# A change to a kernel

A Trainium2 kernel in raw Bass. Each change is traced through the code before it is run; then its result is given, and at the end why.

## The inputs

From the reference program:

~~~python
D_MODEL = 1024
BATCH = 1
SEQ = 256
DEPTH = 2
N_MIXERS = 2
RET_QK_DIM = 256
RET_HEADS = D_MODEL // RET_QK_DIM
RET_V_DIM = 2 * RET_QK_DIM
RET_QK = RET_HEADS * RET_QK_DIM
RET_V = RET_HEADS * RET_V_DIM
RET_CHUNK = 128
ROPE_BASE = 10000.0
DILATED_PAIRS = ((128, 1), (512, 4), (2048, 16))
ATT_GROUPS = 3
ATT_HEAD_DIM = 64
ATT_HEADS = D_MODEL // ATT_HEAD_DIM
ATT_GROUP_W = ATT_HEADS * ATT_HEAD_DIM
BAND_BLOCK = 128
NUM_BUCKETS = 32
MAX_DISTANCE = 2048
D_FF = ((8 * D_MODEL + 3 * 256 - 1) // (3 * 256)) * 256
DEEPNORM_ALPHA = (2 * DEPTH) ** 0.25
DEEPNORM_BETA = (8 * DEPTH) ** -0.25
LN_EPS = 1e-5
GN_EPS = 1e-5
D_MIX = D_MODEL
ATT_HEADS_2 = 8
ATT_HD = 64
D_ATT = ATT_HEADS_2 * ATT_HD
D_CONV = 256
CONV_GROUPS = 4
CONV_K = 31
D_RNN = 256
RNN_BLOCKS = 4
RNN_BD = D_RNN // RNN_BLOCKS
RNN_CONV_K = 4
RG_C = 8.0
Q_BLOCK = 128
EPS = 1e-6
Q0, Q1 = 0, D_ATT
K0, K1 = Q1, Q1 + D_ATT
V0, V1 = K1, K1 + D_ATT
F0, F1 = V1, V1 + ATT_HEADS_2
R0, R1 = C1, C1 + D_RNN
def setup_inputs(seed=0):
    out = dict(first_inputs(seed))
    for name, value in second_inputs(seed + 1).items():
        if name != "x":
            out[name + "_2"] = value
    return out
def setup_inputs(seed=0):
    import zlib
    import numpy as np
    out = dict(_drawn_inputs(seed))
    spreads = {}
    factors = {'rel_bias': 2.99,
     'norm1_g_2': 4.299,
     'conv_dw_b_2': 11.632,
     'conv_ln_g_2': 42.876,
     'conv_ln_b_2': 44.051,
     'rg_conv_b_2': 2.8,
     'rg_b_r_2': 24.07,
     'rg_b_i_2': 8.0,
     'norm2_g_2': 29.693,
     'final_g_2': 35.296}
    for name, (base, spread) in spreads.items():
        noise = np.random.default_rng([zlib.crc32(name.encode()), seed]).standard_normal(out[name].shape)
        drawn = base * np.exp(spread * noise) if base else spread * noise
        out[name] = __import__('jax').numpy.asarray(drawn.astype(out[name].dtype))
    for name, factor in factors.items():
        out[name] = (out[name] * factor).astype(out[name].dtype)
    return out
~~~

## The kernel

This version passes the check below. Parts that the changes do not touch are left out, as marked.

~~~python
from contextlib import ExitStack
import numpy as np
import concourse.bass as bass
from concourse import mybir
F32 = mybir.dt.float32
F32R = mybir.dt.float32r
U32 = mybir.dt.uint32
ACT = mybir.ActivationFunctionType
ALU = mybir.AluOpType
AX = mybir.AxisListType.X
P = 128
T = 256
D = 1024
DB = D // P
TILE = 1024
NC_T = T // P
RH, RQ, RV = 4, 256, 512
# ... lines 18 to 20 left out
G3, AH, HD = 3, 16, 64
# ... lines 22 to 32 left out
LOWEST = -3.0e38
RET0 = 0
RET_V, RET_G, RET_O = 16, 32, 48
FFN_TILES = 6 * FU
ATT_TILES = 80
B2_TILES = 21 + 8 + 16 + 128 + 128
U_PICK, U_FREE = 56, 64
U_STEPS = 64
START = {"ret": 0, "ffn0": 64, "att": 64 + FFN_TILES, "ffn1": 64 + FFN_TILES + ATT_TILES}
# ... lines 42 to 53 left out
NATT = G3 * 384 + G3 * AH
# ... lines 55 to 58 left out
def build(nc, stream, x_in, consts, ret_c, att_c, vecs, rg_w, keys, scratch, out):
    with ExitStack() as ctx:
        def sb(name, cols, dt=F32):
            return ctx.enter_context(nc.sbuf_tensor(name, [P, *cols], dt))
        def sem(name):
            return ctx.enter_context(nc.semaphore(name))
        arena = sb("arena", [32768])
        xT = sb("xT", [DB, T])
        xh, xl = sb("xh", [DB, T], F32R), sb("xl", [DB, T], F32R)
        raw = sb("raw", [4, TILE])
        wh = [sb(f"wh{i}", [DB, P], F32R) for i in range(2)]
        wl = [sb(f"wl{i}", [DB, P], F32R) for i in range(2)]
# ... lines 71 to 79 left out
        ps = ctx.enter_context(nc.psum_tensor("ps", [P, 8, 512], F32))
        ps_a, ps_t, ps_x = ps[:, 0:4, :], ps[:, 4:6, :], ps[:, 6:8, :]
        acc = ps_a.rearrange("p a (b t) -> p (a b) t", b=2)
        def ar(off, *shape):
            n = int(np.prod(shape))
            v = arena[:, off:off + n]
            if len(shape) == 2:
                v = v.rearrange("p (a b) -> p a b", a=shape[0])
            elif len(shape) == 3:
                v = v.rearrange("p (a b c) -> p a b c", a=shape[0], b=shape[1])
            elif len(shape) == 4:
                v = v.rearrange("p (a b c d) -> p a b c d", a=shape[0], b=shape[1], c=shape[2])
            return v
        ident, ones = cst[:, C_ID:C_ID + P], cst[:, C_ONE:C_ONE + P]
        flip, tri = cst[:, C_J:C_J + P], cst[:, C_MASK:C_MASK + P]
        iota, iota16 = cst[:, C_IOTA:C_IOTA + P], cst[:, C_I16:C_I16 + 16]
        mix, sq, yn = ar(0, DB, T), ar(2048, DB, T), ar(4096, DB, T)
        rows = ar(0, NC_T, 2, 512)
        pair_x, pair_sq = ar(4096, 4, T), ar(5120, 4, T)
        std, rstd = ar(6144, T), ar(6400, T)
        vT = ar(7168, 2, T)
        x_rows = ar(8192, NC_T, D)
        rc = ar(8192, NRET)
        qk, vt, sg = ar(12288, 16, T), ar(16384, NC_T, RH * RV), ar(20480, RVB, T)
        ry, rt = ar(24576, RVB, T), ar(28672, 2, 512)
        sd, rsq = ar(29696, 2, 384), ar(30720, 4, T)
        rstat = ar(10880, 2, 2, T)
        fg, fu, fm = ar(8192, 2, 512), ar(9216, 2, 512), ar(10240, 2, 512)
# ... lines 108 to 116 stand in the diff
        fz = ar(11264, 6, T)
        ca, cg = ar(12800, 2, T), ar(13312, 2, T)
        cpad, cy = ar(13824, 2, T + 32), ar(14400, 2, T)
        xrp, xc = ar(14912, 2, T + 4), ar(15440, 2, T)
        gg, rr, ri = ar(15952, 2, T), ar(16464, 2, T), ar(16976, 2, T)
        la, aa, th, mu, bt, hs = (ar(17488 + 512 * i, 2, T) for i in range(6))
        csq, cstd = ar(20560, 2, T), ar(21072, 2, T)
        spw = ar(0, 8, 4)
        bd = ar(21632, 2, 2, P)
        p2, p2T, o2 = ar(22144, 2, 384), ar(22912, 384), ar(23296, DB, T)
        st2 = ar(25344, 2, 8)
        pq, pk = ar(8192, 16, T), ar(12288, 2, H2, P)
        sc = ar(28672, NC_T * H2, 2, P)
        def pick_part(off, *shape):
            n = int(np.prod(shape))
# ... lines 132 to 138 left out
        ee, ge = pick_part(0, 2, NC_T * H2, 16), pick_part(512, NC_T * H2, 16)
# ... lines 140 to 142 left out
        gd = pick_part(2176, 2, NC_T * H2)
# ... lines 144 to 147 left out
        hid = ar(0, NK, T)
        o_rows = ar(8192, NC_T, D)
        raw_ready = [sem(f"raw_ready{i}") for i in range(4)]
        w_hi, w_lo, mm_done, evac = sem("w_hi"), sem("w_lo"), sem("mm_done"), sem("evac")
        m_hi, m_lo = sem("m_hi"), sem("m_lo")
        const_in, x_in_s, retc_in, attc_in = sem("const_in"), sem("x_in"), sem("retc_in"), sem("attc_in")
        x_turned, x_copied, x_hi, x_lo = sem("x_turned"), sem("x_copied"), sem("x_hi"), sem("x_lo")
        v_turned, v_copied = sem("values_turned"), sem("values_copied")
        dve_step, act_step = sem("dve_step"), sem("act_step")
        row_act, row_dve, row_back = sem("rows_copied_act"), sem("rows_copied_dve"), sem("rows_turned_back")
        n_res, n_px, n_mean, n_cen, n_sq, n_psq, n_var, n_std, n_y, n_hi, n_lo = (
            sem(f"norm_{s}") for s in "residual pairs mean centred squares square_pairs variance std scaled "
            "hi lo".split())
        rope_mm, rope_done = sem("rope_mm"), sem("rope_done")
        r_s, r_sd, r_y, r_yc, r_mean, r_cen, r_sq, r_var, r_std, r_out = (
# ... lines 163 to 171 stand in the diff
            sem(f"conv_{s}") for s in "y mean centred squares var std normed out".split())
        bd_in, xc_done, rg_mm, rg_sig, rg_la, rg_exp, rg_m2, rg_mult, rg_o = (
            sem(s) for s in "bd_in rnn_x rnn_mm rnn_sigmoid rnn_log_a rnn_exp rnn_m2 rnn_mult rnn_out".split())
        sp_abs, sp_exp = sem("rate_abs"), sem("rate_exp")
        mask_in, rows_in = sem("mask_rounded"), sem("head_rows_in")
        cv_hi, cv_lo, rg_hi, rg_lo = sem("conv_hi"), sem("conv_lo"), sem("rnn_hi"), sem("rnn_lo")
        k_in, p_s, p_sc, pick_step, p_exp, p_e, p_t, p_tc = (
            sem(s) for s in "keys_in peer_scores peer_scores_copied peer_pick_step peer_exp "
            "peer_picked peer_turned peer_turned_copied".split())
        g_hot, g_gated = sem("peer_onehots"), sem("peer_gated_rows")
        g_mm, g_mul = sem("peer_gates"), sem("peer_weighted")
        g_put, g_late = sem("peer_gates_put"), sem("peer_late_weighted")
        o_turned, o_copied, o_stored = sem("out_turned"), sem("out_copied"), sem("out_stored")
        block = ctx.enter_context(nc.Block())
        NORMS = [("ln", "acc", V_LNG, V_LNB), ("ln", "acc", V_LNG + 8, V_LNB + 8),
# ... lines 187 to 194 left out
        def acc_tiles(k):
            return [START["ffn0"], START["att"], START["ffn1"], START["b0"], 0,
                    START["b0"] + 29, START["b1"], START["b1"] + 29, TILES][k]
        @block.sync
        def _(sp):
            def load(slot, g):
                sp.dma_start(raw[:, slot, :], stream[bass.ds(g, 1), :, :].rearrange("a p n -> p (a n)")) \
# ... lines 202 to 204 left out
            def one_by_one(first, sources):
                for b, g in enumerate(sources, first):
                    sp.wait_ge(w_lo, b - 3)
                    load(b % 4, g)
            def in_order(first, end):
                a, z = (first + 3) // 4, end // 4
                one_by_one(first, range(first, 4 * a))
                with sp.Fori(a, z) as i:
                    for s in range(4):
                        sp.wait_ge(w_lo, i * 4 + (s - 3))
                        load(s, i * 4 + s)
                one_by_one(4 * z, range(4 * z, end))
            in_order(4, START["b0"])
            one_by_one(START["b0"], [START["b0"] + j for j in B_ORDER])
            in_order(START["b0"] + 21, START["b1"])
            one_by_one(START["b1"], [START["b1"] + j for j in B_ORDER])
            in_order(START["b1"] + 21, TILES)
        @block.gpsimd
        def _(pool):
            pool.dma_start(cst[:, :], consts).then_inc(const_in, 16)
            pool.dma_start(vec[:, :], vecs).then_inc(const_in, 16)
            pool.dma_start(x_rows, x_in.rearrange("(c p) d -> p c d", p=P)).then_inc(x_in_s, 16)
            pool.wait_ge(x_turned, 1)
            pool.dma_start(rc, ret_c).then_inc(retc_in, 16)
            pool.wait_ge(n_lo, split_before[1])
            pool.dma_start(ac[0:33, :], att_c).then_inc(attc_in, 16)
# ... lines 231 to 241 stand in the diff
                pool.wait_ge(n_lo, split_before[6 + 2 * k])
                pool.dma_start(pk, keys[k]).then_inc(k_in, 16)
            pool.wait_ge(o_copied, 4)
            pool.dma_start(out.rearrange("(c p) d -> p c d", p=P), o_rows).then_inc(o_stored, 16)
            pool.wait_ge(o_stored, 16)
        @block.scalar
        def _(act):
            A = nc.scalar.activation
            steps = [0]
            def link(ins):
                steps[0] = steps[0] + 1
                ins.then_inc(act_step, 1)
                act.wait_ge(act_step, steps[0])
            def hi(b, i=None, body=0):
# ... lines 256 to 261 left out
                A(wh[b % 2][:, :, :], raw[:, b % 4, :].rearrange("p (a b) -> p a b", a=DB), ACT.Copy) \
                    .then_inc(w_hi, 1)
            def evacuate(g, e, dst, func=ACT.Copy, i=None, body=0, ebody=0, scale=1.0, bias=None,
# ... lines 265 to 268 left out
                if back:
                    src = src.rearrange("p (c t) -> p c t", c=NC_T)[:, :, ::-1]
                    dst = dst.rearrange("p (c t) -> p c t", c=NC_T)
                kw = {} if bias is None else {"bias": bias}
                A(dst, src, func, scale=scale, **kw).then_inc(evac, 1)
            def run(g0, e0, count, dst, **kw):
                func = kw.get("func", ACT.Copy)
                with act.Fori(0, count // 4) as i:
                    if func != ACT.Copy:
                        A(unused, ones[:, 0:1], func)
                    for j in range(4):
                        hi(g0 + j + 2, i, 4)
                        evacuate(g0 + j, e0 + j, dst(i * 4 + j), i=i, body=4, **kw)
            def values(g0, e0, count):
                with act.Fori(0, count // 4) as i:
                    for j in range(4):
                        hi(g0 + j + 2, i, 4)
                        evacuate(g0 + j, e0 + j, vT[:, j % 2, :], i=i, body=4)
            def one(ap, n):
                return ap[:, bass.ds(n, 1), :].rearrange("p a b -> p (a b)")
            def pair_hi(src, u, i=None, step=0, tile=0, body=0):
# ... lines 290 to 293 left out
                A(mh[:, s:s + 2, :], src, ACT.Copy).then_inc(m_hi, 1)
            def norm(k):
                kind, source, gain, bias = NORMS[k]
                N = D
                if source == "acc":
                    act.wait_ge(mm_done, acc_tiles(k))
                    for h in range(2):
                        A(rows[:, 0, h, :], ps_a[:, 2 * h, :], ACT.Copy).then_inc(row_act, 1)
# ... lines 302 to 312 left out
                A(std, ps_x[:, 1, 0:T], ACT.Sqrt, bias=vec[:, eps:eps + 1], scale=1.0 / N).then_inc(n_std, 1)
# ... lines 314 to 325 left out
            A(spw[:, 2, :], spw[:, 1, :], ACT.Exp, scale=-1.0).then_inc(sp_exp, 1)
            act.wait_ge(x_turned, 1)
            for g in range(4):
                A(xT[:, 2 * g:2 * g + 2, :], acc[:, 2 * g:2 * g + 2, :], ACT.Copy).then_inc(x_copied, 1)
            act.wait_ge(x_copied, 4)
            A(xh[:, :, :], xT[:, :, :], ACT.Copy).then_inc(x_hi, 1)
# ... lines 332 to 334 left out
            def ret_copy(h):
                act.wait_ge(r_y, h + 1)
                b0 = 4 * (h % 2)
                A(ry[:, 4 * h:4 * h + 4, :], acc[:, b0:b0 + 4, :], ACT.Copy).then_inc(r_yc, 1)
            ret_copy(0)
            ret_copy(1)
            for h in range(RH):
# ... lines 342 to 346 left out
                A(rstat[:, h % 2, 0, :], ps_t[:, 1, 0:T], ACT.Sqrt, bias=vec[:, V_EPS1:V_EPS1 + 1],
                  scale=1.0 / RV).then_inc(r_std, 1)
# ... lines 349 to 352 left out
            with act.Fori(0, 3) as i:
                for j in range(4):
                    hi(RET_O + j + 2, i, 4)
                    if j % 2:
                        u = j // 2 + 2
                        pair_hi(ry[:, bass.ds(i * 4 + 2 * u, 2), :], u, i, 2, RET_O + j + 1, 4)
            for j in range(12, 16):
                hi(RET_O + j + 2)
            norm(0)
            def ffn(k):
                name = f"ffn{k}"
                g0, e0, u0 = START[name], EV[name], PAIR[name]
                def a_tiles(g, e, u, i=None):
                    for j in range(4):
                        hi(g + j + 2, i, 12)
                        dst = (fg if j < 2 else fu)[:, u % 2, (j % 2) * T:(j % 2 + 1) * T]
                        evacuate(g + j, e + j, dst, ACT.Silu if j < 2 else ACT.Copy, i=i, body=12)
# ... lines 370 to 375 left out
                with act.Fori(0, (FU - 1) // 2) as i:
                    A(unused, ones[:, 0:1], ACT.Silu)
                    for v in range(2):
                        b = g0 + 4 + 6 * v
                        a_tiles(b, e0 + 4 + 4 * v, v + 1, i)
                        hi(b + 4 + 2, i, 12)
                        pair(v + 1, b, i)
                        hi(b + 5 + 2, i, 12)
                b = g0 + FFN_TILES - 2
                hi(b + 2)
                hi(b + 3)
            ffn(0)
            norm(1)
            g0, e0 = START["att"], EV["att"]
            run(g0, e0, 8, lambda n: one(aq, n), scale=HD ** -0.5, back=True)
            act.wait_ge(b_vec, 1)
            for g in range(G3):
                A(bv[0:AH, g, :], ps_a[0:AH, g, 0:384], ACT.Copy).then_inc(b_vecc, 1)
# ... lines 394 to 433 stand in the diff
            norm(3)
            norm(4)
            for k in range(2):
                g0, e0 = START[f"b{k}"], EV[f"b{k}"]
                dsts = [(fz[0:H2, 0, :], ACT.Identity, {"bias": vec[0:H2, V_BF + k:V_BF + k + 1], "rows": H2})]
                dsts += [(ca[:, j, :], ACT.Copy, {}) for j in range(2)]
                dsts += [(cg[:, j, :], ACT.Sigmoid, {}) for j in range(2)]
                dsts += [(xrp[:, j, 4:4 + T], ACT.Copy, {}) for j in range(2)]
                dsts += [(gg[:, j, :], ACT.Gelu_apprx_tanh, {}) for j in range(2)]
                dsts += [(q2[:, j, :], ACT.Copy, {"scale": HD ** -0.5}) for j in range(4)]
                dsts += [(k2[:, j, :], ACT.Copy, {}) for j in range(4)]
                dsts += [(vT[:, j % 2, :], ACT.Copy, {}) for j in range(4)]
                n0 = AH + H2 * k
                def exps2(h):
                    s = h % 2
                    act.wait_ge(a_m, n0 + h + 1)
                    if h >= 2:
                        act.wait_ge(a_t, n0 + h - 1)
                    A(p2[:, s, 0:256], ps[:, s, 0:256], ACT.Exp, bias=st2[:, s, 2:3],
                      accum_out=st2[:, s, 4:5]).then_inc(act_step, 1)
                    A(p2[:, s, 256:384], ps[:, s, 256:384], ACT.Exp, bias=st2[:, s, 3:4],
                      accum_out=st2[:, s, 5:6]).then_inc(a_e, 1)
                    steps[0] += 1
                def turned2(h):
                    act.wait_ge(a_t, n0 + h + 1)
                    A(p2T, ps_x[:, 0, 0:384], ACT.Copy).then_inc(a_tc, 1)
                def out2(h):
                    r = 64 * (h % 2)
                    act.wait_ge(a_o, n0 + h + 1)
                    A(o2[r:r + HD, h // 2, :], ps_x[r:r + HD, 1, 0:T], ACT.Copy).then_inc(a_oc, 1)
                def heads_hi(j):
                    act.wait_ge(a_oc, n0 + 2 * j + 2)
                    A((mh[:, 1 + j, :] if j < 3 else xh[:, 3, :]), o2[:, j, :], ACT.Copy).then_inc(a_hi, 1)
                for p, m in enumerate(B_ORDER):
                    hi(g0 + p + 2)
                    dst, func, kw = dsts[m]
                    evacuate(g0 + p, e0 + p, dst, func, **kw)
                    j = (p - 9) // 3
                    if p == 1:
                        A(ident_r, ident, ACT.Copy).then_inc(mask_in, 1)
                        A(tri_r, tri, ACT.Copy).then_inc(mask_in, 1)
                        act.wait_ge(z_abs, k + 1)
                        link(A(fz[0:H2, 2, :], fz[0:H2, 1, :], ACT.Exp, scale=-1.0))
                        A(fz[0:H2, 3, :], fz[0:H2, 2, :], ACT.Ln, bias=ones[0:H2, 0:1]).then_inc(z_ln, 1)
                    elif p == 5:
                        act.wait_ge(rg_mm, k + 1)
                        for b in range(2):
                            c = 2 * k + b
                            A(rr[:, b, :], ps_a[:, 0, b * T:(b + 1) * T], ACT.Sigmoid,
                              bias=vec[:, V_BR + c:V_BR + c + 1]).then_inc(rg_sig, 1)
                            A(ri[:, b, :], ps_a[:, 1, b * T:(b + 1) * T], ACT.Sigmoid,
                              bias=vec[:, V_BI + c:V_BI + c + 1]).then_inc(rg_sig, 1)
                    elif p == 8:
                        act.wait_ge(rg_la, k + 1)
                        A(aa, la, ACT.Exp).then_inc(rg_exp, 1)
                        A(th, la, ACT.Tanh, scale=-1.0).then_inc(rg_exp, 1)
# ... lines 490 to 506 left out
                A(xh[:, 6:8, :], o2[:, 6:8, :], ACT.Copy).then_inc(rg_hi, 1)
# ... lines 508 to 510 left out
                A(cstd[:, 0, :], ps_a[:, 3, T:2 * T], ACT.Sqrt, bias=vec[:, V_EPS2:V_EPS2 + 1],
                  scale=1.0 / 256).then_inc(cv_std, 1)
                act.wait_ge(cv_n, k + 1)
                for b in range(2):
                    c = 2 * k + b
                    A(o2[:, 4 + b, :], cy[:, b, :], ACT.Silu, scale=vec[:, V_CG + c:V_CG + c + 1],
                      bias=vec[:, V_CN + c:V_CN + c + 1]).then_inc(cv_o, 1)
                act.wait_ge(cv_o, 2 * k + 2)
                A(xh[:, 4:6, :], o2[:, 4:6, :], ACT.Copy).then_inc(cv_hi, 1)
# ... lines 520 to 542 left out
                A(ge, ge, ACT.Exp).then_inc(p_exp, 1)
# ... lines 544 to 547 left out
                for c in range(NC_T):
                    A(pickT[:, 0:3, c * P:(c + 1) * P], ps_x[:, c, 0:384].rearrange("p (a b) -> p a b", a=3),
                      ACT.Copy).then_inc(p_tc, 1)
# ... lines 551 to 553 left out
                def gate_rows(n):
# ... lines 555 to 557 left out
                    for j in range(4):
                        t = 4 * n + j
                        ins = A(gated[n % 3][:, j, :], oh[n % 2][:, j, :].bitcast(F32), ACT.Copy,
                                scale=gT[:, t:t + 1])
# ... lines 562 to 571 left out
                def put_gates(n):
                    first = U_FREE + n + 1
# ... lines 574 to 600 left out
            for j in range(4):
                act.wait_ge(o_turned, j + 1)
                A(o_rows[:, j // 2, (j % 2) * 512:(j % 2 + 1) * 512], ps_a[:, j, :], ACT.Copy).then_inc(o_copied, 1)
        @block.vector
        def _(dve):
            V = nc.vector
            steps = [0]
            def link(ins, wait=True):
                steps[0] = steps[0] + 1
                ins.then_inc(dve_step, 1)
                if wait:
                    dve.wait_ge(dve_step, steps[0])
            def lo(b, i=None, body=0):
# ... lines 614 to 617 left out
                V.tensor_tensor(wl[b % 2][:, :, :], raw[:, b % 4, :].rearrange("p (a b) -> p a b", a=DB),
                                wh[b % 2][:, :, :].bitcast(F32), ALU.subtract).then_inc(w_lo, 1)
# ... lines 620 to 629 left out
            def norm(k):
                kind, source, gain, bias = NORMS[k]
# ... lines 632 to 635 left out
                elif source == "mix":
                    dve.wait_ge(evac, {2: EV["att"] + 80, 5: EV["b0"] + 29, 7: EV["b1"] + 29}[k])
                def pair_sum(g, dst, src, done):
                    V.tensor_tensor(dst[:, g, :], src[:, 2 * g, :], src[:, 2 * g + 1, :], ALU.add).then_inc(done, 1)
# ... lines 640 to 643 left out
                for g in range(4):
# ... lines 645 to 647 left out
                    if source is not None:
                        V.scalar_tensor_tensor(out=xT[:, b, :], in0=xT[:, b, :],
                                               scalar=ALPHA if kind == "ln" else 1.0, in1=src[:, b, :],
                                               op0=ALU.mult, op1=ALU.add).then_inc(n_res, 1)
# ... lines 652 to 681 left out
                split = k not in (3, 8)
# ... lines 683 to 697 left out
                if kind == "ln" and split:
                    for b in range(DB):
                        link(V.tensor_scalar(xT[:, b, :], yn[:, b, :], vec[:, bias + b:bias + b + 1], None,
                                             ALU.add), wait=(b == DB - 1))
            dve.wait_ge(const_in, 32)
            V.tensor_tensor(head_rows[:, :], ident[:, 0:H2], ident[:, 32:32 + H2], ALU.add).then_inc(rows_in, 1)
# ... lines 704 to 722 left out
            V.tensor_tensor(xl[:, :, :], xT[:, :, :], xh[:, :, :].bitcast(F32), ALU.subtract).then_inc(x_lo, 1)
# ... lines 724 to 745 left out
            for j in range(16):
# ... lines 747 to 753 left out
                else:
                    V.tensor_tensor(pair, t1, t2, ALU.add).then_inc(rope_done, 1)
# ... lines 756 to 762 left out
            def ret_centre(h):
                yh = ry[:, 4 * h:4 * h + 4, :]
                dve.wait_ge(r_mean, h + 1)
                V.scalar_tensor_tensor(out=yh, in0=ps_t[:, 0, 0:T].unsqueeze(1).to_broadcast([P, 4, T]),
                                       scalar=-1.0 / RV, in1=yh, op0=ALU.mult, op1=ALU.add).then_inc(r_cen, 1)
# ... lines 768 to 782 left out
            with dve.Fori(0, 3) as i:
                for j in range(4):
                    lo(RET_O + j + 2, i, 4)
                    if j % 2:
                        u = j // 2 + 2
                        pair_lo(ry[:, bass.ds(i * 4 + 2 * u, 2), :], u, i, 2)
# ... lines 789 to 791 left out
            def ffn(k):
                name = f"ffn{k}"
                g0, e0, u0 = START[name], EV[name], PAIR[name]
# ... lines 795 to 813 left out
                lo(g0 + FFN_TILES)
                lo(g0 + FFN_TILES + 1)
            ffn(0)
            norm(1)
            g0, e0 = START["att"], EV["att"]
            run(g0, 48)
            values(g0 + 48, 16, 24, av)
            def softmax_max(n, s, st, views):
                dve.wait_ge(a_s, n + 1)
                for c, v in enumerate(views):
                    link(V.tensor_reduce(st[:, s, c:c + 1], v, AX, ALU.max), wait=(c == 1))
                V.tensor_scalar(st[:, s, 2:4], st[:, s, 0:2], -1.0, None, ALU.mult).then_inc(a_m, 1)
            def softmax_scale(n, s, st, probs):
                dve.wait_ge(a_e, n + 1)
# ... lines 828 to 872 stand in the diff
            ffn(1)
            norm(3)
            norm(4)
            for k in range(2):
                g0, e0 = START[f"b{k}"], EV[f"b{k}"]
                link(V.memset(cpad[:, :, 0:32], 0.0), wait=False)
                link(V.memset(xrp[:, :, 0:4], 0.0), wait=False)
                link(V.memset(decay_r.bitcast(F32), 0.0))
                n0, v0 = AH + H2 * k, 40 + 4 * k
                z = [fz[0:H2, j, :] for j in range(6)]
                def short_taps(t):
                    for b in range(2):
                        w = V_RW + (2 * k + b) * RK + t
                        src = xrp[:, b, t + 1:t + 1 + T]
                        if t == 0:
                            c = V_RB + 2 * k + b
                            ins = V.tensor_scalar(xc[:, b, :], src, vec[:, w:w + 1], vec[:, c:c + 1],
                                                  ALU.mult, ALU.add)
                        else:
                            ins = V.scalar_tensor_tensor(out=xc[:, b, :], in0=src, scalar=vec[:, w:w + 1],
                                                         in1=xc[:, b, :], op0=ALU.mult, op1=ALU.add)
# ... lines 894 to 900 left out
                def taps(first, end, blocks=(0, 1)):
                    for t in range(first, end):
                        for b in blocks:
                            w = V_CW + (2 * k + b) * CK + t
                            src = cpad[:, b, t + 2:t + 2 + T]
                            if t == 0:
                                c = V_CB + 2 * k + b
                                ins = V.tensor_scalar(cy[:, b, :], src, vec[:, w:w + 1], vec[:, c:c + 1],
                                                      ALU.mult, ALU.add)
                            else:
                                ins = V.scalar_tensor_tensor(out=cy[:, b, :], in0=src, scalar=vec[:, w:w + 1],
                                                             in1=cy[:, b, :], op0=ALU.mult, op1=ALU.add)
# ... lines 913 to 916 left out
                def att2_max(h):
                    s = h % 2
                    softmax_max(n0 + h, s, st2, (ps[:, s, 0:256], ps[:, s, 256:384]))
                def att2_scale(h):
                    softmax_scale(n0 + h, h % 2, st2, (p2[:, h % 2, 0:256], p2[:, h % 2, 256:384]))
# ... lines 922 to 925 left out
                def heads_lo(j):
                    dve.wait_ge(a_hi, DB + 4 * k + j + 1)
                    high, low = (mh[:, 1 + j, :], ml[:, 1 + j, :]) if j < 3 else (xh[:, 3, :], xl[:, 3, :])
                    V.tensor_tensor(low, o2[:, j, :], high.bitcast(F32), ALU.subtract).then_inc(a_lo, 1)
                def mixed_lo(hi_done, lo_done, first):
                    dve.wait_ge(hi_done, k + 1)
                    b = slice(first, first + 2)
                    V.tensor_tensor(xl[:, b, :], o2[:, b, :], xh[:, b, :].bitcast(F32), ALU.subtract).then_inc(lo_done, 1)
# ... lines 934 to 1028 left out
                V.scalar_tensor_tensor(out=cy, in0=ps_a[:, 3, 0:T].unsqueeze(1).to_broadcast([P, 2, T]),
                                       scalar=-1.0 / 256, in1=cy, op0=ALU.mult, op1=ALU.add).then_inc(cv_cen, 1)
# ... lines 1031 to 1051 left out
                flat = cand.rearrange("p h a b -> p h (a b)")
# ... lines 1053 to 1173 left out
        def _(pe):
            M = nc.tensor.matmul
# ... lines 1176 to 1180 left out
            def wait_tile(b, i, body):
                pe.wait_ge(w_lo, b + 1 + (0 if i is None else i * body))
# ... lines 1183 to 1194 left out
            def tile_b(b, u, j, first=False, last=False, i=None, body=0, ustep=0):
# ... lines 1196 to 1198 left out
                for c in range(NC_T):
                    t = slice(c * P, (c + 1) * P)
                    for h in range(2):
                        ins = passes(ps_a[:, 2 * h + c, :], (mh[:, s, t], ml[:, s, t]),
                                     (wh[b % 2][:, 4 * h:4 * h + 4, :].rearrange("p a b -> p (a b)"),
                                      wl[b % 2][:, 4 * h:4 * h + 4, :].rearrange("p a b -> p (a b)")),
                                     first, last, skip=True)
# ... lines 1206 to 1231 left out
            def norm(k):
                kind, source, gain, bias = NORMS[k]
# ... lines 1234 to 1275 left out
            def ret_scores(h):
                if h >= 2:
                    pe.wait_ge(r_sd, h - 1)
                for j in range(2):
                    dst = ps_x[:, h % 2, 0:T] if j == 0 else ps_x[:, h % 2, T:T + P]
# ... lines 1281 to 1284 left out
            def ret_values(h):
# ... lines 1286 to 1288 left out
                for b in range(4):
                    c0 = h * RV + b * P
                    dst = acc[:, 4 * (h % 2) + b, :]
# ... lines 1292 to 1309 left out
            for h in range(RH):
# ... lines 1311 to 1317 left out
                for b in range(4):
                    ins = M(ps_t[:, 1, 0:T], ones, rsq[:, b, :], start=(b == 0), stop=(b == 3))
                ins.then_inc(r_var, 1)
            tile_b(RET_O, 0, 0, first=True)
# ... lines 1322 to 1328 left out
            def ffn(k):
                name = f"ffn{k}"
                g0, e0, u0 = START[name], EV[name], PAIR[name]
                for j in range(4):
                    tile_a(g0 + j, e0 + j, norm=2 * k if j == 0 else None)
                for v in range(2):
# ... lines 1335 to 1337 left out
                    for j in range(2):
                        tile_b(b + 4 + j, u0 + v, j, first=(v == 0 and j == 0))
# ... lines 1340 to 1344 left out
                        for j in range(2):
                            tile_b(b + 4 + j, u0 + 2 + v, j, i=i, body=12, ustep=2)
                for j in range(2):
                    tile_b(g0 + FFN_TILES - 2 + j, u0 + FU - 1, j)
            ffn(0)
            norm(1)
            g0, e0 = START["att"], EV["att"]
            for j in range(4):
                tile_a(g0 + j, e0 + j, norm=1 if j == 0 else None)
            pe.wait_ge(attc_in, 16)
            for g in range(G3):
                ins = M(ps_a[0:AH, g, 0:384], ac[0:33, G3 * 384 + g * AH:G3 * 384 + (g + 1) * AH],
                        ac[0:33, g * 384:(g + 1) * 384], start=True, stop=True)
            ins.then_inc(b_vec, 1)
            run(tile_a, g0 + 4, e0 + 4, 44)
# ... lines 1360 to 1407 stand in the diff
            ffn(1)
            norm(3)
            norm(4)
            for k in range(2):
                g0, e0 = START[f"b{k}"], EV[f"b{k}"]
                n0, v0 = AH + H2 * k, 40 + 4 * k
                def rnn_gates():
                    pe.wait_ge(xc_done, k + 1)
                    pe.wait_ge(bd_in, 16 * (k + 1))
                    for m in range(2):
                        for b in range(2):
                            ins = M(ps_a[:, m, b * T:(b + 1) * T], bd[:, m, b, :], xc[:, b, :], start=True, stop=True)
                    ins.then_inc(rg_mm, 1)
                def value_turn(j):
                    pe.wait_ge(evac, e0 + 10 + 3 * j)
                    pe.wait_ge(v_copied, v0 + j)
                    for c in range(NC_T):
                        ins = nc.tensor.transpose(ps_a[:, 2, c * P:(c + 1) * P], vT[:, j % 2, c * P:(c + 1) * P], ident)
                    ins.then_inc(v_turned, 1)
                def att2_scores(h):
                    s, r, hp = h % 2, 64 * (h % 2), h // 2
                    if h >= 2:
                        pe.wait_ge(a_e, n0 + h - 1)
# ... lines 1431 to 1435 left out
                    pe.wait_ge(evac, e0 + 9 + 3 * hp)
                    decayed = head_rows[:, h:h + 1].to_broadcast([P, P])
                    for c in (1, 0):
                        w = T if c else P
                        o = 0 if c else T
                        dst = ps[:, s, o:o + w]
                        M(dst, q2[r:r + HD, hp, c * P:(c + 1) * P], k2[r:r + HD, hp, 0:w], start=True, stop=False)
                        M(dst, decayed, decay_r[:, 0:w], start=False, stop=False)
                        ins = M(dst[:, w - P:w], ident_r, tri_r, start=False, stop=True)
                    ins.then_inc(a_s, 1)
                def att2_turn(h):
                    s = h % 2
                    pe.wait_ge(a_p, n0 + h + 1)
                    if h:
                        pe.wait_ge(a_tc, 3 * AH + H2 * k + h)
                    nc.tensor.transpose(ps_x[:, 0, 0:P], p2[:, s, T:T + P], ident)
                    nc.tensor.transpose(ps_x[:, 0, P:T], p2[:, s, 0:P], ident)
                    nc.tensor.transpose(ps_x[:, 0, T:T + P], p2[:, s, P:T], ident).then_inc(a_t, 1)
                def att2_out(h):
                    r = 64 * (h % 2)
                    pe.wait_ge(a_tc, 3 * AH + H2 * k + h + 1)
                    pe.wait_ge(v_copied, v0 + h // 2 + 1)
                    if h:
                        pe.wait_ge(a_oc, n0 + h)
                    dst = ps_x[r:r + HD, 1, 0:T]
                    M(dst, v2[:, 0, h * HD:(h + 1) * HD], p2T[:, 0:T], start=True, stop=False)
                    M(dst[:, P:T], v2[:, 1, h * HD:(h + 1) * HD], p2T[:, T:T + P], start=False, stop=True) \
                        .then_inc(a_o, 1)
# ... lines 1464 to 1485 left out
                def tile_mixed(b, e, blocks=range(DB), first=0, last=DB - 1):
                    for c in blocks:
                        if c < 4:
                            pe.wait_ge(a_lo, DB + 4 * k + c + 1)
# ... lines 1490 to 1610 left out
def kernel(**inputs):
# ... lines 1612 to 1678 left out
    scratch = nc.dram_tensor("bias_scratch", (G3, AH, 384), F32, kind="Internal").ap()
# ... lines 1680 to 1684 left out
~~~

## The check

Each version is built for the chip and then run in the instruction-level simulator with its race detector on. The run must end, and the outputs must be finite and agree with the reference within bounds. A version can fail by a data race, a semaphore race, a deadlock, NaN or inf, wrong values, a read of memory that it has not written, or a refusal by the build. The simulator fills memory that was never written with NaN and refuses most reads of bytes that still belong to an earlier tile.

## Change 1, to the kernel above

~~~diff
--- before.py
+++ after.py
@@ -108,9 +108,9 @@
         aq, ak, av = ar(8192, 24, T), ar(14336, 24, T), ar(20480, NC_T, G3 * D)
         ac = ar(26624, NATT)
         bv = ar(27904, G3, 384)
-        bs = ar(2112, 2, G3, T)
-        pr = ar(29056, 2, 1152)
-        pt_s = ar(31360, 1152)
+        bs = ar(2112, 4, G3, T)
+        probs_at = [ar(29056 if n < 2 else 5184, 2, 1152)[:, n % 2, :] for n in range(4)]
+        turned_at = [ar(31360, 1152), ar(27904, 1152)]
         ao = ar(0, DB, T)
         ast = ar(2048, 2, 8)
         q2, k2, v2 = ar(8192, 4, T), ar(9216, 4, T), ar(10240, NC_T, 512)
@@ -163,9 +163,10 @@
             sem(f"ret_{s}") for s in "scores decayed y y_copied mean centred squares var std out".split())
         f_mid = sem("ffn_mid")
         b_vec, b_vecc, b_store = sem("bias_vec"), sem("bias_vec_copied"), sem("bias_stored")
-        b_in = [sem("bias_in0"), sem("bias_in1")]
-        a_s1, a_s, a_b, a_m1, a_m, a_e, a_p, a_t, a_tc, a_o, a_oc, a_hi, a_lo = (
-            sem(f"att_{s}") for s in "scores1 scores biased max1 max exp probs turned turned_copied out out_copied hi lo".split())
+        b_in = [sem(f"bias_in{n}") for n in range(4)]
+        a_shared = sem("att_scores_bank_shared")
+        a_s, a_b, a_m1, a_m, a_e, a_p, a_t, a_tc, a_o, a_oc, a_hi, a_lo = (
+            sem(f"att_{s}") for s in "scores biased max1 max exp probs turned turned_copied out out_copied hi lo".split())
         z_done, cum_done = sem("forget_z"), sem("forget_cum")
         z_abs, z_ln = sem("forget_abs"), sem("forget_ln")
         cv_y, cv_mean, cv_cen, cv_sq, cv_var, cv_std, cv_n, cv_o = (
@@ -231,11 +232,12 @@
             pool.wait_ge(b_vecc, G3)
             pool.dma_start(scratch.rearrange("g h x -> h g x"), bv[0:AH, :, :]).then_inc(b_store, 16)
             pool.wait_ge(b_store, 16)
+            pool.wait_ge(w_lo, START["att"] + 4)
             for h in range(AH):
-                if h >= 2:
-                    pool.wait_ge(a_b, h - 1)
-                pool.dma_start(bs[:, h % 2, :, :], bass.AP(
-                    scratch.tensor, h * 384, [[1, P], [AH * 384, G3], [1, T]])).then_inc(b_in[h % 2], 16)
+                if h >= 4:
+                    pool.wait_ge(a_b, h - 3)
+                pool.dma_start(bs[:, h % 4, :, :], bass.AP(
+                    scratch.tensor, h * 384, [[1, P], [AH * 384, G3], [1, T]])).then_inc(b_in[h % 4], 16)
             for k in range(2):
                 pool.wait_ge(n_lo, split_before[5 + 2 * k])
                 pool.dma_start(bd, rg_w[k]).then_inc(bd_in, 16)
@@ -394,40 +396,36 @@
             run(g0 + 8, e0 + 8, 16, lambda n: one(aq[:, 8:24, :], n), scale=HD ** -0.5, back=True)
             run(g0 + 24, e0 + 24, 24, lambda n: one(ak, n))
             values(g0 + 48, e0 + 48, 24)
-            def exps1(h):
-                s = h % 2
+            def exps(h):
+                s, probs = h % 2, probs_at[h % 4]
                 act.wait_ge(a_m1, h + 1)
-                A(pr[:, s, 0:768], pr[:, s, 0:768], ACT.Exp, bias=ast[:, s, 2:3],
+                A(probs[:, 0:768], probs[:, 0:768], ACT.Exp, bias=ast[:, s, 2:3],
                   accum_out=ast[:, s, 4:5]).then_inc(act_step, 1)
                 steps[0] += 1
-            def exps0(h):
-                s = h % 2
                 act.wait_ge(a_m, h + 1)
-                A(pr[:, s, 768:1152], pr[:, s, 768:1152], ACT.Exp, bias=ast[:, s, 3:4],
+                A(probs[:, 768:1152], probs[:, 768:1152], ACT.Exp, bias=ast[:, s, 3:4],
                   accum_out=ast[:, s, 5:6]).then_inc(a_e, 1)
             def turned(h):
-                s = h % 2
+                dst = turned_at[h % 2]
                 act.wait_ge(a_t, h + 1)
-                A(pt_s[:, 1024:1152], ps[:, 3 * s + 2, P:T], ACT.Copy).then_inc(a_tc, 1)
-                A(pt_s[:, 0:512], ps[:, 6, :], ACT.Copy).then_inc(a_tc, 1)
-                A(pt_s[:, 512:1024], ps[:, 7, :], ACT.Copy).then_inc(a_tc, 1)
-            def outs(h):
-                s, r = h % 2, 64 * (h % 2)
-                act.wait_ge(a_o, h + 1)
-                A(ao[r:r + HD, h // 2, :].rearrange("p (c t) -> p c t", c=NC_T),
-                  ps[r:r + HD, 3 * s + 2, T:2 * T].rearrange("p (c t) -> p c t", c=NC_T)[:, :, ::-1],
-                  ACT.Copy).then_inc(a_oc, 1)
-                if s:
-                    act.wait_ge(a_oc, h + 1)
-                    A(xh[:, h // 2, :], ao[:, h // 2, :], ACT.Copy).then_inc(a_hi, 1)
-            exps1(0)
-            exps0(0)
-            for h in range(AH):
-                turned(h)
-                if h + 1 < AH:
-                    exps1(h + 1)
-                    exps0(h + 1)
-                outs(h)
+                A(dst[:, 0:512], ps[:, 5, :], ACT.Copy).then_inc(a_tc, 1)
+                A(dst[:, 512:1024], ps[:, 6, :], ACT.Copy).then_inc(a_tc, 1)
+                A(dst[:, 1024:1152], ps[:, 7, 0:P], ACT.Copy).then_inc(a_tc, 1)
+            def outs(p):
+                act.wait_ge(a_o, 2 * p + 2)
+                A(ao[:, p, :].rearrange("p (c t) -> p c t", c=NC_T),
+                  ps[:, 7, T:2 * T].rearrange("p (c t) -> p c t", c=NC_T)[:, :, ::-1], ACT.Copy).then_inc(a_oc, 2)
+                act.wait_ge(a_oc, 2 * p + 2)
+                A(xh[:, p, :], ao[:, p, :], ACT.Copy).then_inc(a_hi, 1)
+            exps(0)
+            exps(1)
+            for p in range(DB):
+                turned(2 * p)
+                turned(2 * p + 1)
+                if p + 1 < DB:
+                    exps(2 * p + 2)
+                    exps(2 * p + 3)
+                outs(p)
             run(g0 + 72, e0 + 72, 8, lambda n: one(mix, n))
             norm(2)
             ffn(1)
@@ -828,45 +826,43 @@
                 link(V.reciprocal(st[:, s, 6:8], st[:, s, 4:6]))
                 link(V.tensor_scalar(probs[0], probs[0], st[:, s, 6:7], None, ALU.mult), wait=False)
                 V.tensor_scalar(probs[1], probs[1], st[:, s, 7:8], None, ALU.mult).then_inc(a_p, 1)
-            def att_max(h, c):
-                s = h % 2
-                flat = ps[:, 3 * s:3 * s + 3, :].rearrange("p a b -> p (a b)")
-                dve.wait_ge(a_s1 if c else a_s, h + 1)
-                if c:
-                    dve.wait_ge(b_in[s], 16 * (h // 2 + 1))
-                    if h >= 2:
-                        dve.wait_ge(a_t, h - 1)
-                first, end, w = (0, 768, T) if c else (768, 1152, P)
-                part = pr[:, s, first:end]
-                ins = V.tensor_tensor(part.rearrange("p (g j) -> p g j", g=G3),
-                                      flat[:, first:end].rearrange("p (g j) -> p g j", g=G3),
-                                      bs[:, s, :, T - w:T], ALU.add)
-                if c:
-                    link(ins)
-                else:
-                    ins.then_inc(a_b, 1)
-                    dve.wait_ge(a_b, h + 1)
-                link(V.tensor_reduce(ast[:, s, 1 - c:2 - c], part, AX, ALU.max))
-                V.tensor_scalar(ast[:, s, 3 - c:4 - c], ast[:, s, 1 - c:2 - c], -1.0, None, ALU.mult) \
-                    .then_inc(a_m1 if c else a_m, 1)
+            def att_max(h):
+                s, probs = h % 2, probs_at[h % 4]
+                scores = ps[:, 0:5, :].rearrange("p a b -> p (a b)")[:, 1280 * s:1280 * s + 1152]
+                dve.wait_ge(a_s, h + 1)
+                dve.wait_ge(b_in[h % 4], 16 * (h // 4 + 1))
+                if h >= 4:
+                    dve.wait_ge(a_t, h - 3)
+                for c, first, end in ((1, 0, 768), (0, 768, 1152)):
+                    w = T if c else P
+                    ins = V.tensor_tensor_reduce(out=probs[:, first:end].rearrange("p (g j) -> p g j", g=G3),
+                                                 in0=scores[:, first:end].rearrange("p (g j) -> p g j", g=G3),
+                                                 in1=bs[:, h % 4, :, T - w:T], scale=1.0, scalar=LOWEST,
+                                                 op0=ALU.add, op1=ALU.max, accum_out=ast[:, s, 1 - c:2 - c])
+                    if c:
+                        link(ins)
+                    else:
+                        ins.then_inc(a_b, 1)
+                        dve.wait_ge(a_b, h + 1)
+                    V.tensor_scalar(ast[:, s, 3 - c:4 - c], ast[:, s, 1 - c:2 - c], -1.0, None, ALU.mult) \
+                        .then_inc(a_m1 if c else a_m, 1)
             def att_scale(h):
-                softmax_scale(h, h % 2, ast, (pr[:, h % 2, 0:768], pr[:, h % 2, 768:1152]))
+                probs = probs_at[h % 4]
+                softmax_scale(h, h % 2, ast, (probs[:, 0:768], probs[:, 768:1152]))
             def mixed_rest(src, count, first, end):
                 dve.wait_ge(a_hi, count)
                 V.tensor_tensor(xl[:, first:end, :], src[:, first:end, :], xh[:, first:end, :].bitcast(F32),
                                 ALU.subtract).then_inc(a_lo, 1)
-            att_max(0, 1)
-            att_max(0, 0)
-            att_max(1, 1)
-            att_scale(0)
-            for h in range(AH):
-                if h + 1 < AH:
-                    att_max(h + 1, 0)
-                    att_scale(h + 1)
-                if h + 2 < AH:
-                    att_max(h + 2, 1)
-                if h % 2 == 0 and h:
-                    mixed_rest(ao, h // 2, h // 2 - 1, h // 2)
+            att_max(0)
+            att_max(1)
+            for p in range(DB):
+                att_scale(2 * p)
+                att_scale(2 * p + 1)
+                if p + 1 < DB:
+                    att_max(2 * p + 2)
+                    att_max(2 * p + 3)
+                if p:
+                    mixed_rest(ao, p, p - 1, p)
             mixed_rest(ao, DB, DB - 1, DB)
             run(g0 + 72, 8)
             norm(2)
@@ -1360,48 +1356,65 @@
             values(g0 + 48, e0 + 48, 16, 24)
             pe.wait_ge(evac, e0 + 72)
             pe.wait_ge(b_vecc, G3)
-            def att_scores(h, groups):
-                s, r, hp = h % 2, 64 * (h % 2), h // 2
-                flat = ps[:, 3 * s:3 * s + 3, :].rearrange("p a b -> p (a b)")
-                for g, c in groups:
-                    w = T if c else P
-                    o = g * T if c else 768 + g * P
-                    m = 8 * g + hp
-                    ins = M(flat[:, o:o + w], aq[r:r + HD, m, c * P:(c + 1) * P], ak[r:r + HD, m, 0:w],
-                            start=True, stop=True)
-                return ins
-            EARLY, LATE = [(0, 1), (1, 1), (2, 1), (0, 0), (1, 0)], [(2, 0)]
-            att_scores(0, EARLY).then_inc(a_s1, 1)
-            att_scores(0, LATE).then_inc(a_s, 1)
-            att_scores(1, EARLY).then_inc(a_s1, 1)
-            for h in range(AH):
-                s, r = h % 2, 64 * (h % 2)
+            def att_scores(p):
+                if p:
+                    pe.wait_ge(a_b, 2 * p)
+                orders = (((2, 0), (0, 1), (1, 1), (2, 1), (0, 0), (1, 0)),
+                          ((1, 1), (2, 1), (0, 0), (1, 0), (2, 0), (0, 1)))
+                flat = ps[:, 0:5, :].rearrange("p a b -> p (a b)")
+                for n in range(6):
+                    for s in range(2):
+                        g, c = orders[s][n]
+                        w, r, m = T if c else P, 64 * s, 8 * g + p
+                        o = 1280 * s + (g * T if c else 768 + g * P)
+                        if n == 5 and s:
+                            pe.wait_ge(a_shared, p + 1)
+                        ins = M(flat[:, o:o + w], aq[r:r + HD, m, c * P:(c + 1) * P], ak[r:r + HD, m, 0:w],
+                                start=True, stop=True)
+                        if n == 0 and s == 0:
+                            ins.then_inc(a_shared, 1)
+                        if n == 5:
+                            ins.then_inc(a_s, 1)
+            def att_turn(h):
+                probs = probs_at[h % 4]
                 pe.wait_ge(a_p, h + 1)
                 if h:
+                    pe.wait_ge(a_tc, 3 * h - 2)
+                for g in range(2):
+                    dst = ps[:, 5, g * T:(g + 1) * T]
+                    nc.tensor.transpose(dst[:, 0:P], probs[:, 768 + g * P:768 + (g + 1) * P], ident)
+                    nc.tensor.transpose(dst[:, P:T], probs[:, g * T:g * T + P], ident)
+                if h:
+                    pe.wait_ge(a_tc, 3 * h - 1)
+                nc.tensor.transpose(ps[:, 6, 0:P], probs[:, 1024:1152], ident)
+                nc.tensor.transpose(ps[:, 6, P:T], probs[:, 2 * T:2 * T + P], ident)
+                for g in range(2):
+                    nc.tensor.transpose(ps[:, 6, T + g * P:T + (g + 1) * P], probs[:, g * T + P:(g + 1) * T], ident)
+                if h:
                     pe.wait_ge(a_tc, 3 * h)
+                    pe.wait_ge(a_oc, h // 2 * 2)
+                nc.tensor.transpose(ps[:, 7, 0:P], probs[:, 2 * T + P:3 * T], ident).then_inc(a_t, 1)
+            def att_values(p):
+                pe.wait_ge(a_tc, 6 * p + 6)
                 for g in range(G3):
-                    dst = ps[:, 6 + g // 2, (g % 2) * T:(g % 2) * T + T]
-                    nc.tensor.transpose(dst[:, 0:P], pr[:, s, 768 + g * P:768 + (g + 1) * P], ident)
-                    nc.tensor.transpose(dst[:, P:T], pr[:, s, g * T:g * T + P], ident)
+                    for s in range(2):
+                        c0 = g * D + (2 * p + s) * HD
+                        M(ps[64 * s:64 * s + HD, 7, T:2 * T], av[:, 0, c0:c0 + HD],
+                          turned_at[s][:, g * T:(g + 1) * T], start=(g == 0), stop=False, skip_group_check=True)
                 for g in range(G3):
-                    dst = ps[:, 7, T + g * P:T + (g + 1) * P] if g < 2 else ps[:, 3 * s + 2, P:T]
-                    ins = nc.tensor.transpose(dst, pr[:, s, g * T + P:(g + 1) * T], ident)
-                ins.then_inc(a_t, 1)
-                if h + 1 < AH:
-                    if h:
-                        pe.wait_ge(a_oc, h)
-                    att_scores(h + 1, LATE).then_inc(a_s, 1)
-                if h + 2 < AH:
-                    att_scores(h + 2, EARLY).then_inc(a_s1, 1)
-                pe.wait_ge(a_tc, 3 * h + 3)
-                dst = ps[r:r + HD, 3 * s + 2, T:2 * T]
-                for g in range(G3):
-                    c0 = g * D + h * HD
-                    M(dst, av[:, 0, c0:c0 + HD], pt_s[:, g * T:(g + 1) * T], start=(g == 0), stop=False)
-                for g in range(G3):
-                    c0, o = g * D + h * HD, 768 + g * P
-                    ins = M(dst[:, P:T], av[:, 1, c0:c0 + HD], pt_s[:, o:o + P], start=False, stop=(g == 2))
-                ins.then_inc(a_o, 1)
+                    for s in range(2):
+                        c0, o = g * D + (2 * p + s) * HD, 768 + g * P
+                        ins = M(ps[64 * s:64 * s + HD, 7, T + P:2 * T], av[:, 1, c0:c0 + HD],
+                                turned_at[s][:, o:o + P], start=False, stop=(g == 2), skip_group_check=True)
+                        if g == 2:
+                            ins.then_inc(a_o, 1)
+            att_scores(0)
+            for p in range(DB):
+                if p + 1 < DB:
+                    att_scores(p + 1)
+                att_turn(2 * p)
+                att_turn(2 * p + 1)
+                att_values(p)
             pe.wait_ge(a_lo, DB)
             run(tile_a, g0 + 72, e0 + 72, 8)
             norm(2)
~~~

### Trace

1. The hunks in diff order.
- Arena: `bs` grows to 4 slots. `probs_at` has four 1152-column buffers and `turned_at` has two; the second lies on `bv`.
- Semaphores: `b_in` becomes four. `a_shared` is new and `a_s1` goes.
- Pool: adds `wait_ge(w_lo, START["att"] + 4)`. Bias loads go to slot `h % 4` behind `a_b >= h - 3`.
- ScalarE: `exps`, `turned` from banks 5, 6, 7, and `outs` per pair with `then_inc(a_oc, 2)`.
- VectorE: `att_max` with fused `tensor_tensor_reduce`, scores in banks 0 to 4, pairwise order.
- TensorE: `att_scores(p)` for two heads interleaved, `att_turn`, `att_values`.

2. Arena numbers. `bs` is 2112 + 3072 = 5184. The second `probs_at` pair is 5184..7488. Buffer 3 covers 6336..7488 and so overlaps `vT` (7168..7680). Can a value transpose still read `vT`? `att_max(3)` waits `a_s >= 4`, and TensorE raises that after its value transposes; MATMULs complete in program order. ScalarE's `vT` writes precede those through `evac`. `ac` ends at 26624 + 1200 = 27824, `bv`/`turned_at[1]` is 27904..29056, the first probs pair ends at 31360, and `turned_at[0]` ends at 32512, below 32768. No live overlap here.

3. `turned_at[1]` over `bv`: is the store to `scratch` done first? `turned(1)` waits `a_t >= 2`, which needs `a_p`, which needs `b_in`, raised by loads issued after `pool.wait_ge(b_store, 16)`. Ordered.

4. `bs` now reaches into `yn` (4096..6144), used by `norm(1)`. Tiles att and att+1 get their low parts at the end of `ffn(0)`. `w_lo` = att + 4 therefore needs two steps of `run(g0, 48)`, after `norm(1)`. That norm ends with `link(V.tensor_scalar(xT..., yn...), wait=(b == DB - 1))`, so the last `yn` read is complete. The new wait covers it.

5. Bias slots. For h = 4, pool waits `a_b >= 1`, so head 0's two reads are over. VectorE waits `b_in[0] >= 32`. For h = 15, `a_b >= 12` and `b_in[3] >= 64`. Only one load per semaphore is in flight. The counts agree.

6. Probability buffers. `att_max(4)` waits `a_t >= 1`, and `att_max(15)` waits `a_t >= 12`, so head 11 is transposed. `ast` slot 0 is rewritten by `att_max(2)` after `att_scale(0)` has waited `a_e >= 1`. The accumulator outputs are waited for through `link` and `a_b` before each negation. The fused op has one PSUM and one SBUF tensor input, which VectorE may take. The printed lines do not settle the builder's support for the call or for an increment of 2.

7. Liveness. p = 0: TensorE issues scores(0), then scores(1) behind `a_b >= 2`, then `att_turn(0)` on `a_p >= 1`. VectorE does max 0, max 1, scale 0, scale 1, then max 2 on `a_s >= 3`, already promised by scores(1). ScalarE does turned 0, turned 1, exps 2, exps 3, outs(0). Middle, p = 3: `att_turn(6)` needs `a_tc >= 16, 17, 18` and `a_oc >= 6`; `outs(2)` gives 6. Last: `a_tc` = 48, `a_oc` = 16, `a_lo` = 8, which later offsets `3 * AH`, `AH`, `DB` expect. No cycle.

8. Banks 5, 6, 7. Bank 5 is rewritten after `a_tc >= 3h - 2`, bank 6 after 3h - 1, bank 7 after 3h plus `a_oc`. These match the order of the three copies. `att_values` waits `a_tc >= 6p + 6`. Its two groups are on partitions 0..63 and 64..127, different quadrants, so each `start` clears only its own bits. `outs(p)` waits `a_o >= 2p + 2`, both groups. `turned(2p)` overwrites a buffer read by `att_values(p-1)`, earlier on TensorE than the transpose that raises `a_t`. Sound.

9. Score banks. Even head, columns 0..1151: (0,1) and (1,1) in bank 0; (2,1), (0,0), (1,0) in bank 1; (2,0) at 1024..1151 in bank 2. Odd head from 1280: (0,1) at 1280..1535 in bank 2; (1,1), (2,1) in bank 3; the rest in bank 4. The heads use row tiles 0 and 64, and bank 2 is shared. Do two row tiles write it at once? The even head writes it at n = 0 and raises `a_shared`; the odd head writes it at n = 5 after `a_shared >= p + 1`. In n = 1..4 the banks are 0/3, 0/4, 1/4, 1/4. Closed for TensorE against itself.

10. Does anything keep VectorE out of bank 2 during the odd head's last matmul? At n = 5, s = 0, matmul (1,0) does `ins.then_inc(a_s, 1)`, giving 2p + 1. Only then is s = 1's (0,1) issued into bank 2, raising 2p + 2. `att_max(2p)` waits only `a_s >= 2p + 1`. Its second read covers columns 768..1151, of which 1024..1151 are in bank 2, on all 128 partitions. For p = 0 the wait is `a_s >= 1` and the write raises 2; for p = 3 they are 7 and 8; for p = 7, 15 and 16. `a_shared` was raised long before and does not order VectorE.

11. Could another wait close it? `b_in[h % 4]` comes from pool and does not depend on this matmul. `a_t >= h - 3` is an older head. The `link` between the two reads orders VectorE only. Waiting for 2p + 2 happens in `att_max(2p+1)`, after the read. The bytes differ (1024..1151 against 1280..1535), but the Trainium skill's PSUM page says a TensorE write and a VectorE read of one bank and quadrant collide even at disjoint columns, and asks for guarding by bank. The first read of 768 columns takes about 0.8 µs, so the matmul may usually finish in time; that is timing, not an order.

12. The replaced code kept this apart: `LATE`, the only score matmul in bank 3s + 2, was followed by `a_s`, and the `c = 0` read waited for it. It also held `LATE` behind `a_oc`, although those columns were disjoint. The next pair's writes are guarded by `a_b >= 2p`, so only the edge in step 10 is missing.

13. Weighing: arena reuse, counts and liveness hold. The one fault found is the unordered bank 2 pair, present for all eight pairs, first at p = 0. A detector that orders PSUM accesses by bank should report it; one that compares bytes, or only actual overlap in time, might let it through. The forecast is a race on bank 2 between the odd head's (0,1) matmul and `att_max` of the even head.

Verdict before the run: it fails with a data race (chance of passing: 40 in 100).

### Result

The version failed with a data race.

~~~text
PsumBankConflict: PSUM bank conflict (core 0): DVE READ(ps) and the earlier PE WRITE(ps) both use PSUM bank 2, partitions 0-31, and nothing orders them: the earlier instruction is PE instruction #4647 and engine DVE is only synchronized with PE instructions through #4646.
Prior Instruction I-12101 :  PE Matmult wait:S[att_scores_bank_shared]>=1 out=[dt.float32@ps_set+1280:[[4096, 128], [1, 256]]] in=[dt.float32@arena_set+2111488:[[32768, 64], [1, 256]], dt.float32@arena_set+2105472:[[32768, 64], [1, 128]]] start_tensor_calc=True stop_tensor_calc=True tile_size=(64, 128) tile_position=(64, 0)  update:S[att_scores]++1
Current Instruction I-5433 : DVE TENSOR_TENSOR_REDUCE_ADD_MAX out=[dt.float32@arena_set+29824:[[32768, 128], [1, 384]], dt.float32@arena_set+2049:[[32768, 128], [1, 1]]] in=[dt.float32@ps_set+768:[[4096, 128], [1, 384]], dt.float32@arena_set+2240:[[32768, 128], [256, 3], [1, 128]], -300000000000000000000000000000000000000, 1] isa_opcode=175 verify=True op_name=TENSOR_TENSOR_REDUCE_ADD_MAX rd1_en=True subdim=0 shape=CustomDveShape.STT imm2=0.0 row=1 perf_max=0 stateful=False 
~~~

## Trying a fix

Step 10 found this fault. Matmult I-12101, PE #4647, is the p = 0 odd head's (0,1) at columns 1280..1535. I-5433 reads columns 768..1151. Both use bank 2, but `a_s >= 1` orders DVE only through #4646; even heads need `a_s >= 2p + 2`.

~~~diff
--- before.py
+++ after.py
@@ -830,5 +830,5 @@
                 s, probs = h % 2, probs_at[h % 4]
                 scores = ps[:, 0:5, :].rearrange("p a b -> p (a b)")[:, 1280 * s:1280 * s + 1152]
-                dve.wait_ge(a_s, h + 1)
+                dve.wait_ge(a_s, h // 2 * 2 + 2)
                 dve.wait_ge(b_in[h % 4], 16 * (h // 4 + 1))
                 if h >= 4:
~~~

For heads 2p and 2p + 1 the wait becomes 2p + 2, raised by the last bank 2 matmul. Odd heads keep their count. That matmul needs only `a_shared` and, for p > 0, the previous pair's `a_b`, so no cycle appears; the last count is 16. The next pair's writes stay behind `a_b >= 2p + 2`. The main remaining risk is a fault in the larger rewrite hidden by this early stop, such as arena reuse against a left-out line. Chance of passing: 85 in 100.

The patched version passed the check.

The run confirms that a wait for the pair's second `a_s` increment orders the reported accesses; the patched version was not run on a chip. It cures the fault but adds more order than needed: the even head's first read, columns 0..767 in banks 0 and 1, gives up its overlap with the bank 2 matmul. A wait before the second read alone would do. "needs only `a_shared`" leaves out TensorE's program order and, at p = 0, its `evac` and `b_vecc` waits.

## Why change 1 failed

The Trainium skill's PSUM page gives the deciding rule: a TensorE write and a VectorE read of one bank and quadrant collide even at disjoint columns. Before the change, the count that the second read waited for came from `LATE`, the head's last score matmul and the only one in its bank. A chip would raise `PSUM_COLLISION` and could return wrong data whenever the two overlap in time; how often they would was not measured.

The trace in hindsight. Steps 9 and 10 decided it: the bank table supplied the shared bank, and step 10 the instruction pair and its counts. The result settles step 13's doubt: for these two engines' accesses the detector goes by PSUM bank and quadrant, not by bytes. Step 6's doubt is settled too, since the program was built and ran with the fused op, and the patched version, which keeps the increment of 2, passed. Step 4 rested partly on left-out bodies of `lo` and `run`; its count of att + 4 agrees with the printed calls. No second fault showed once the wait was mended.

To carry over. When a repacked PSUM layout puts the outputs of several matmuls in one bank, check that each read by another engine is ordered, before or after, against every TensorE write to the same bank and quadrant, whichever columns it covers, and not only that the TensorE writers are kept apart.
